# A change to a kernel

A Trainium2 kernel in Tile. Each change is traced through the code before it is run; then its result is given, and at the end why.

## The inputs

From the reference program:

~~~python
D_MODEL = 1024
BATCH = 1
SEQ = 1024
DEPTH = 1
D_MIX = D_MODEL
GLA_WIDTH = D_MIX // 2
S5_WIDTH = D_MIX - GLA_WIDTH
GLA_HEADS = 4
GLA_DV = GLA_WIDTH // GLA_HEADS
GLA_DK = GLA_DV // 2
GLA_LOWRANK = 16
GLA_TAU = 16.0
GLA_CHUNK = 64
S5_CH = 16
S5_GROUPS = S5_WIDTH // S5_CH
S5_STATE = 64
DT_MIN = 1e-3
DT_MAX = 1e-1
N_EXPERTS = 32
TOP_K = 4
D_FF = D_MODEL
SWIGLU_ALPHA = 1.702
SWIGLU_LIMIT = 7.0
MOE_BLOCK = 128
EPS = 1e-6
Q_COLS = GLA_HEADS * GLA_DK
K_COLS = GLA_HEADS * GLA_DK
V_COLS = GLA_WIDTH
G_COLS = GLA_WIDTH
A_COLS = GLA_LOWRANK
U_COLS = S5_WIDTH
N_IN = Q_COLS + K_COLS + V_COLS + G_COLS + A_COLS + U_COLS
SPLITS = [Q_COLS, Q_COLS + K_COLS, Q_COLS + K_COLS + V_COLS, Q_COLS + K_COLS + V_COLS + G_COLS,
          Q_COLS + K_COLS + V_COLS + G_COLS + A_COLS]
kernel_name = "hymba_gla_s5_moe_block"
~~~

The reference program's inputs, by name, type and shape:

~~~text
x: float32 [1, 1024, 1024]
c: float32 [1, 1024]
ada_w: float32 [1, 1024, 6144]
ada_b: float32 [1, 6144]
mix_pre_g: float32 [1, 1024]
mix_post_g: float32 [1, 1024]
ffn_pre_g: float32 [1, 1024]
ffn_post_g: float32 [1, 1024]
w_in: float32 [1, 1024, 2064]
w_alpha: float32 [1, 16, 256]
b_alpha: float32 [1, 256]
gla_norm_g: float32 [1, 128]
s5_lambda_re: float32 [1, 32, 64]
s5_lambda_im: float32 [1, 32, 64]
s5_log_dt: float32 [1, 32]
s5_b_re: float32 [1, 32, 64, 16]
s5_b_im: float32 [1, 32, 64, 16]
s5_c_re: float32 [1, 32, 16, 64]
s5_c_im: float32 [1, 32, 16, 64]
s5_d: float32 [1, 32, 16]
s5_glu_w: float32 [1, 512, 512]
s5_glu_b: float32 [1, 512]
w_out: float32 [1, 1024, 1024]
router_w: float32 [1, 1024, 32]
router_b: float32 [1, 32]
exp_w_gu: float32 [1, 32, 1024, 2048]
exp_b_gu: float32 [1, 32, 2048]
exp_w_down: float32 [1, 32, 1024, 1024]
exp_b_down: float32 [1, 32, 1024]
~~~

## The kernel

This version passes the check below. Parts that the changes do not touch are left out, as marked.

~~~python
from contextlib import ExitStack
import math
import numpy as np
import concourse.bass as bass
import concourse.tile as tile
from concourse import mybir
from concourse.bass import ds
from concourse._compat import with_exitstack
F32 = mybir.dt.float32
F32R = mybir.dt.float32r
F16 = mybir.dt.float16
I32 = mybir.dt.int32
U32 = mybir.dt.uint32
AF = mybir.ActivationFunctionType
OP = mybir.AluOpType
# ... lines 16 to 25 left out
LOOK = 3.0
# ... lines 27 to 37 left out
def hybrid_layer_kernel(ctx: ExitStack, tc: tile.TileContext, I, out, dbg=None):
    nc = tc.nc
    V, A, P, PE, SP = nc.vector, nc.scalar, nc.gpsimd, nc.tensor, nc.sync
    sb = ctx.enter_context(tc.tile_pool(name="sb", bufs=1))
    dr = ctx.enter_context(tc.tile_pool(name="dr", bufs=1, space=DRAM))
# ... lines 43 to 47 left out
    def slot(tag, dt=F32):
        n = int(SLOT_KB[tag[0]] * 256)
        return sb.tile([128, n], dt, name=tag, tag=tag)
    def carve(base, kb, *dims):
        n = 1
        for d in dims:
            n *= d
        o = int(round(kb * 256))
        v = base[:, o:o + n]
        if len(dims) == 2:
            v = v.rearrange("p (a b) -> p a b", a=dims[0])
        elif len(dims) == 3:
            v = v.rearrange("p (a b c) -> p a b c", a=dims[0], b=dims[1])
        return v
    def view(kb, *dims, dt=F32):
        n = 1
        for d in dims:
            n *= d
        o = int(round(kb * 256))
        w = n if dt in (F32, F32R, I32, U32) else n // 2
        assert o + w <= int(SBKB * 256), (kb, dims)
        v = S[:, o:o + w]
        if dt != F32:
            v = v.bitcast(dt)
        if len(dims) == 2:
            v = v.rearrange("p (a b) -> p a b", a=dims[0])
        elif len(dims) == 3:
            v = v.rearrange("p (a b c) -> p a b c", a=dims[0], b=dims[1])
        elif len(dims) == 4:
            v = v.rearrange("p (a b c d) -> p a b c d", a=dims[0], b=dims[1], c=dims[2])
        return v
    class Ring:
# ... lines 80 to 82 left out
        def next(self):
            self.i += 1
            return self.v[self.i % len(self.v)]
    small_at = [68.5]
    def small(*dims, dt=F32):
        n = 1
        for d in dims:
            n *= d
        kb = small_at[0]
        small_at[0] += n / 256
        return view(kb, *dims, dt=dt)
# ... lines 94 to 105 left out
    def add(o, a, b, e=None):
# ... lines 107 to 109 left out
    def ts(o, a, s1, op0, s2=None, op1=None, e=None):
        if op1 is None:
            (e or V).tensor_scalar(o, a, s1, None, op0=op0)
        else:
            (e or V).tensor_scalar(o, a, s1, s2, op0=op0, op1=op1)
    def stt(o, a, s, b, op0, op1, **kw):
        V.scalar_tensor_tensor(o, a, s, b, op0=op0, op1=op1, **kw)
    def bc(ap, axis, n):
        u = ap.unsqueeze(axis)
        shape = list(u.shape)
        shape[axis] = n
        return u.to_broadcast(shape)
    def copyA(o, i, scale=None):
        if scale is None:
            A.activation(o, i, AF.Copy)
        else:
# ... lines 126 to 151 stand in the diff
    def vec(us):
        busy[0] = max(busy[0], now[0]) + us
# ... lines 154 to 161 stand in the diff
    jp = view(TB, 128).bitcast(I32)
    P.iota(jp, pattern=[[1, 128]], base=0, channel_multiplier=-1)
    ones = small(128)
    V.memset(ones, 1.0)
    ts(ident, jp, 0.0, OP.is_equal)
    gmask = small(128)
    ts(gmask, jp, 0.0, OP.is_ge)
    V.memset(gmask[0:64, 64:128], 0.0)
    before16, ones16 = small(64).bitcast(F16), small(64).bitcast(F16)
    ts(before16, jp, 0.0, OP.is_gt)
    V.memset(ones16, 1.0)
    xap = I["x"][0]
    R0, R1, R2, R3 = 0, 16, 32, 48
    C0, C1, E2, E3 = slot("C0"), slot("C1"), slot("E2"), slot("E3")
    FB = {t_: slot(t_, F32R) for t_ in ("B0", "B1")}
    HN = [slot(f"A{k}", F32R) for k in range(8)]
    crow = view(TB + 0.5, 128)
    vecs = view(TB + 1, 128)
    v2 = view(TB + 1.5, 128)
    ld = view(TB + 2, 2)
    ada_r = Ring([R1 + 8, R1 + 12, R3 + 8, R3 + 12], 1024)
    SP.dma_start(crow[0:8], I["c"][0].rearrange("(a b) -> a b", b=128))
    A.dma_start(v2[0:16], I["s5_lambda_re"][0].rearrange("(a b) p -> a (b p)", b=2))
    A.dma_start(v2[16:32], I["s5_lambda_im"][0].rearrange("(a b) p -> a (b p)", b=2))
    A.dma_start(ld[32:48], I["s5_log_dt"][0].rearrange("(a b) -> a b", b=2))
    braw = [carve(C0, i, 16, 16) for i in range(2)]
    for i, nm in enumerate(("s5_b_re", "s5_b_im")):
        a_ = I[nm]
        A.dma_start(braw[i], bass.AP(tensor=a_.tensor, offset=a_.offset, ap=[[16, 128], [2048, 16], [1, 16]]))
    craw = [carve(C0, 2 + 2 * i, 4, 128) for i in range(2)]
    for i, nm in enumerate(("s5_c_re", "s5_c_im")):
        a_ = I[nm]
        for dup in range(2):
            P.dma_start(craw[i][:, :, dup * 64:dup * 64 + 64],
                        bass.AP(tensor=a_.tensor, offset=a_.offset, ap=[[64, 128], [8192, 4], [1, 64]]))
    dmat = view(R0 + 4, 32, 16)
    P.dma_start(dmat.rearrange("p g h -> p (g h)"), rows_bcast(I["s5_d"], 512))
    small_mix = small_at[0]
    walpha = small(256)
    P.memset(walpha, 0.0)
    for i in range(2):
        P.dma_start(walpha[16 * i:16 * i + 16], I["w_alpha"][0])
    rwt = small(8, 32)
    P.dma_start(rwt, I["router_w"][0].rearrange("(k p) e -> p k e", p=128))
    rbb, rb2, rwc = small(32), small(32), small(32)
    rw2 = walpha.rearrange("p (k e) -> p k e", k=8)
    P.dma_start(rbb, rows_bcast(I["router_b"], 32))
    cs, vt = small(8), small(24)
    p0 = trb(24)
    PE.transpose(p0[:, 0:8], crow[0:8], ident[0:8, 0:8])
    A.activation(cs, p0[:, 0:8], AF.Silu)
    w_st = [view(R3, 8, 256), view(R3 + 8, 8, 256)]
    w_cols = [1552, 1808, 256, 0, 512, None, 768, 1024, 1280]
    wst_of = [w_st[int(i == 1)] for i in range(9)]
    def fetch(i):
        if w_cols[i] is None:
            SP.dma_start(view(R3, 4, 512), I["s5_glu_w"][0].rearrange("(k p) c -> p k c", p=128))
        else:
            SP.dma_start(wst_of[i], I["w_in"][0, :, w_cols[i]:w_cols[i] + 256].rearrange("(k p) c -> p k c", p=128))
    def ada_row(i, mod_c):
        o = [mmb(512), mmb(512)]
        for k in range(8):
            st = ada_r.next()
            SP.dma_start(st, I["ada_w"][0, k * 128:(k + 1) * 128, i * 1024:(i + 1) * 1024])
            for h in range(2):
                PE.matmul(o[h][0:1], cs[:, k:k + 1], st[:, 512 * h:512 * h + 512], start=(k == 0), stop=(k == 7))
# ... lines 228 to 236 left out
    def rsqrt(r, v, t, h):
# ... lines 238 to 241 left out
        for _ in range(3):
            if list(v.shape)[1] == 1:
                stt(t, r, r, h, OP.mult, OP.mult)
# ... lines 245 to 247 left out
            stt(r, t, 1.5, r, OP.add, OP.mult)
# ... lines 249 to 252 left out
    G = [[view(R1 + 8 * hf + 4 * i, 16, 64) for i in range(2)] for hf in range(2)]
    rot = [[carve(E2, 4 * i, 8, 128) for i in range(2)], [carve(E3, 4 * i, 8, 128) for i in range(2)]]
# ... lines 255 to 257 left out
    Y_d = dr.tile([512, 8, 128], F32, name="Y_d")
    U16 = view(R2, 32, 128)
    u8a = [small(16), small(16)]
    def cmul(o, x, y, t, neg_im=False, e=None):
# ... lines 262 to 266 left out
        if neg_im:
            stt(o[1], t[0], -1.0, t[1], OP.mult, OP.subtract)
        else:
            add(o[1], t[0], t[1], e)
    def s5_prep():
# ... lines 272 to 282 left out
        def exp_poly(o, x):
# ... lines 284 to 288 left out
            yield stt(r, k, -hi, x, OP.mult, OP.add)
            yield stt(r, k, -lo, r, OP.mult, OP.add)
            yield ts(e, k, 127.0, OP.add, 8388608.0, OP.mult)
            yield ts(p, r, 1.0 / 5040.0, OP.mult)
            for c_ in (1 / 720.0, 1 / 120.0, 1 / 24.0, 1 / 6.0, 0.5, 1.0):
                yield stt(p, p, c_, r, OP.add, OP.mult)
            yield stt(o, p, 1.0, e.bitcast(F32), OP.add, OP.mult)
        def poly(o, z, cf, last):
            yield ts(o, z, cf[0], OP.mult)
            for c_ in cf[1:]:
                yield stt(o, o, c_, z, OP.add, OP.mult)
            yield last()
        def weave(*gs):
            gs = list(gs)
            while gs:
                for g in list(gs):
                    if next(g, StopIteration) is StopIteration:
                        gs.remove(g)
# ... lines 307 to 313 left out
        def reduce_angle():
# ... lines 315 to 319 left out
            yield stt(rr, kk, -c1, lidt, OP.mult, OP.add)
            yield stt(rr, kk, -c2, rr, OP.mult, OP.add)
            yield stt(rr, kk, -c3, rr, OP.mult, OP.add)
# ... lines 323 to 327 left out
        weave(poly(sn, zz, [sg / f(n_) for n_, sg in ((13, 1), (11, -1), (9, 1), (7, -1), (5, 1), (3, -1))],
                   lambda: stt(sn, sn, 1.0, rr, OP.add, OP.mult)),
# ... lines 330 to 332 left out
        stt(sin1, sn, 2.0, co, OP.mult, OP.mult)
        stt(t0_, sn, -2.0, sn, OP.mult, OP.mult)
# ... lines 335 to 373 left out
        tb = [carve(C0, 6 + i, 16, 16) for i in range(2)]
        cmul(bb, braw, [bc(fr, 2, 16), bc(fi, 2, 16)], tb)
        yield "v", 3.5
    def s5_rot():
        for hf in range(2):
            for i in range(2):
                P.memset(rot[hf][i][:, :, 0:1], 1.0 - i)
        wk, wn, t16 = u8a, [small(16), small(16)], [small(16), small(16)]
        n = 1
        while n < 128:
            for hf in range(2):
                tr4 = [carve(C1, 2 * i, 8, n) for i in range(2)]
                gl = slice(8 * hf, 8 * hf + 8)
                ro = rot[hf]
                cmul([ro[i][:, :, n:2 * n] for i in range(2)], [ro[i][:, :, 0:n] for i in range(2)],
                     [bc(wk[i][:, gl], 2, n) for i in range(2)], tr4, e=P)
            if 2 * n < 128:
                cmul(wn, wk, wk, t16, e=P)
# ... lines 392 to 401 left out
    def s5_g(hs):
        for h8 in hs:
            gs = slice(2 * h8, 2 * h8 + 2)
            gt = [view(R0 + 10 + i, 2, 8, 16) for i in range(2)]
            tg = [view(R0 + 12 + i, 2, 8, 16) for i in range(2)]
            pas = [bc(pa[i][:, 0:8, gs].rearrange("p s g -> p g s"), 3, 16) for i in range(2)]
            cmul(gt, pas, [bc(bb[i][:, gs], 2, 8) for i in range(2)], tg)
            yield "v", 2.1
            yield "sync", 0.3
            for i in range(2):
                pt = trb(2, 128)
                for q in range(2):
                    PE.transpose(pt[:, q], gt[i][:, q].rearrange("p s h -> p (s h)"), ident)
# ... lines 415 to 420 stand in the diff
        mul(dmat, dmat, bc(eye16, 1, 32))
        V.memset(kr[:, :, 0:8], 0.0)
        repz = [[view(R0 + 10 + 2 * g2 + i, 2, 8, 16) for i in range(2)] for g2 in range(2)]
        for g2 in range(2):
            for i in range(2):
                V.memset(repz[g2][i], 0.0)
        yield "v", 1.5
        for s8 in range(8):
            gs = slice(2 * s8, 2 * s8 + 2)
            ca = [view(TB + 1.125 * i, 2, 9, 16) for i in range(2)]
            tg = [view(TB + 2.25 + 1.125 * i, 2, 9, 16) for i in range(2)]
# ... lines 432 to 440 left out
            yield "sync", 0.8
            for g2 in range(2):
                pk = axb(2, 128)
                for gp in range(2):
                    for i in range(2):
                        PE.matmul(pk[:, gp], repz[g2][i][:, gp].rearrange("p s h -> p (s h)"),
                                  ca[i][:, gp, 0:8].rearrange("p d h -> p (d h)"), start=(i == 0), stop=(i == 1))
                copyA(kr.rearrange("p (a b) d h -> p a b (d h)", b=2)[:, :, g2, 128:256], pk)
            yield "pe", 1.8
            yield "lag", 0.6
            add(kr[:, :, 8], kr[:, :, 8], dmat[:, 4 * s8:4 * s8 + 4])
# ... lines 452 to 457 stand in the diff
        zr, zi, r1, r2 = (carve(C1, 2 * i, 4, 128) for i in range(4))
        for g2 in range(2):
            V.memset(XY[hf][g2][:, :, 0:1], 0.0)
        for q in range(2):
            gl = slice(4 * q, 4 * q + 4)
            dps = [axb(4, 128), axb(4, 128)]
            for j in range(4):
                for i in range(2):
                    for g2 in range(2):
                        g = 2 * (4 * q + j) + g2
                        PE.matmul(dps[i][64 * g2:64 * g2 + 64, j], G[hf][i][:, g], U16[:, 16 * hf + g], start=True, stop=True)
            yield "pe", 2.3
            yield "lag", 0.3
# ... lines 471 to 495 left out
    T8, C8 = ([carve(t_, o, 8, 128) for t_ in (E2, E3)] for o in (0, 4))
    def load_tc(Q):
        g8 = slice(8 * Q, 8 * Q + 8)
        SP.dma_start(T8[Q % 2], T_d[:, g8].rearrange("p g t h -> p g (t h)"))
        SP.dma_start(C8[Q % 2], CA_d[:, g8])
    def s5_outs():
        y8 = [C1[:, 1024 * i:1024 * i + 1024].rearrange("p (a b c) -> p a b c", a=4, b=2)
              for i in range(2)]
        load_tc(1)
        yield "lag", 2.0
        for Q in range(4):
            hf = Q // 2
            for g2 in range(2):
                yp = axb(4, 128)
                for j in range(4):
                    gl = 2 * j + g2
                    PE.matmul(yp[:, j], T8[Q % 2][:, gl], U16[:, 8 * Q + gl], start=True, stop=False)
# ... lines 513 to 525 stand in the diff
        for _ in range(n):
            try:
                next(gen)
            except StopIteration:
                return
    rows = [ada_row(1, mod[:, 8:16]), ada_row(0, mod[:, 0:8])]
    take(rows[0], 3)
    SP.dma_start(vecs[0:16], I["ada_b"][0, 0:2048].rearrange("(a b) -> a b", b=128))
    SP.dma_start(vecs[16:24], I["mix_pre_g"][0].rearrange("(a b) -> a b", b=128))
    vecs2 = view(TB + 2.5, 128)
    for nm, r_, n in (("s5_glu_b", 0, 4), ("b_alpha", 4, 2), ("gla_norm_g", 6, 1)):
        P.dma_start(vecs2[r_:r_ + n], I[nm][0].rearrange("(a b) -> a b", b=128))
# ... lines 538 to 558 left out
    X0, X1 = slot("E0"), slot("E1")
    xa = [view(R2 + 4 * b, 1024) for b in range(4)] + [carve(X0, 0, 1024), carve(X0, 4, 1024), carve(X1, 0, 1024),
                                                       carve(X1, 4, 1024)]
# ... lines 562 to 564 left out
    def conv(i, src=None):
        hi, lo = (FB[t_] for t_ in (("B0", "B1") if i % 2 == 0 else ("E0", "E1")))
        hi, lo = carve(hi, 0, 8, 256), carve(lo, 0, 8, 256)
        src = wst_of[i] if src is None else src
# ... lines 569 to 578 left out
    stt(a1, mod[:, 8:16], 1.0, vt[:, 16:24], OP.add, OP.mult)
# ... lines 580 to 582 left out
    SP.dma_start(aw_st, I["w_in"][0, :, 1536:1552].rearrange("(k p) c -> p k c", p=128))
# ... lines 584 to 586 left out
    hx_r = [view(TB, 512), view(TB + 2, 512)]
# ... lines 588 to 590 left out
    def x_half(q):
        c4 = slice(4 * q, 4 * q + 4)
        for b in range(4 * q, 4 * q + 4):
            A.activation(view(TB, 1024), xa[b], AF.Square, accum_out=sst[:, b:b + 1])
# ... lines 595 to 646 left out
    now[0] = busy[0] = 36.0
# ... lines 648 to 652 left out
    for t_ in ("E0", "E1"):
        FB[t_] = slot(t_, F32R)
# ... lines 655 to 662 left out
    zt, linit = view(R3 + 8, 512), view(R3 + 10, LS // 4, 2).bitcast(I32)
    V.memset(zt, 0.0)
    P.memset(linit, 0)
    P.iota(linit[:, :, 0], pattern=[[1, LS // 4]], base=0, channel_multiplier=LS // 4)
    ts(linit[:, :, 0], linit[:, :, 0], 127, OP.bitwise_and, T, OP.bitwise_or)
    for q in range(2):
        P.dma_start(hn2_d[T:NR, 512 * q:512 * q + 512], zt)
    for b in range(NR // 128):
        for q in range(2):
            P.dma_start(ff_d[q][128 * b:128 * b + 128], zt)
    P.dma_start(L_d.rearrange("(p j) c -> p (j c)", p=128), linit.rearrange("p j c -> p (j c)"))
    background(g_a, now[0])
# ... lines 675 to 679 left out
    for half in range(2):
        u_tile(1, 0, half)
        if half == 0:
            conv(2)
            fetch(3)
            finish(g_a)
            st_a = s5_states(0)
            background(st_a, now[0] + 5.0)
            background(g_b, now[0])
        u_tile(1, 1, half)
    finish(g_b)
    g_ca, st_b = s5_ca(), s5_states(1)
    def in_turn(*g_):
        for g in g_:
            yield from g
    g_s5 = in_turn(g_ca, st_b)
    background(g_s5, now[0])
    load_u(1)
    finish(st_a)
    bcum = view(R1, 2, 1024)
    kT, qT = view(R3 + 8, 2, 1024), view(R0, 2, 1024)
    V.memset(bcum[:, 1], 0.0)
    e2 = carve(E2, 0, 2, 1024)
# ... lines 703 to 721 left out
        vec(1.2)
    A.activation(e2, e2, AF.Exp, scale=-1.0)
    A.activation(e2, e2, AF.Ln, bias=1.0)
    m64 = carve(E2, 0, 1024)
    dec = small(2, 16)
    def gates():
        for c in range(2):
            sub(bcum[:, c], bcum[:, c], e2[:, c])
            yield "v", 1.2
        P.memset(m64, 1.0)
        P.memset(m64.rearrange("p (n j) -> p n j", j=64)[:, :, 0:1], 0.0)
# ... lines 733 to 738 stand in the diff
    acc, ada4 = view(R1 + 8, 512), [view(R1 + 10 + 2 * i, 512) for i in range(3)]
    def ada_rest():
        for i in range(2, 6):
            for h in range(2):
                for k in range(8):
# ... lines 744 to 754 stand in the diff
                A.dma_start(RW_d[0, 8 * (i - 2) + 4 * h:8 * (i - 2) + 4 * h + 4].rearrange("a b -> (a b)"), acc[0:1])
# ... lines 756 to 762 stand in the diff
        for nm, r_ in (("mix_post_g", 0), ("ffn_pre_g", 16), ("ffn_post_g", 24)):
            SP.dma_start(rg1[r_:r_ + 8], I[nm][0].rearrange("(a b) -> a b", b=128))
        P.iota(pcol, pattern=[[1, 1]], base=0, channel_multiplier=1, allow_small_or_imprecise_dtypes=True)
        ts(radd[:, 0:1], pcol, 16.0, OP.is_ge)
        ts(radd[:, 1:2], pcol, 24.0, OP.is_lt)
        mul(radd[:, 0:1], radd[:, 0:1], radd[:, 1:2])
        yield "lag", 5.0
        stt(rw1[0:32], rw1[0:32], radd[0:32, 0:1], rb1[0:32], OP.add, OP.add)
        mul(rw1[0:32], rw1[0:32], rg1[0:32])
        SP.dma_start(RW_d[1], rw1[0:32])
        yield "v", 0.6
        yield "sync", 0.3
        pt = trb(32)
        PE.transpose(pt, rw1[0:32], ident[0:32, 0:32])
        V.tensor_copy(rwc, pt)
        mul(rw2, rwt, bc(rwc[:, 16:24], 2, 32))
        yield "v", 0.5
        yield "sync", 0.3
        pb = trb(32)
        for k in range(8):
            PE.matmul(pb, rwc[:, 8 + k:9 + k].to_broadcast([128, 128]), rwt[:, k], start=(k == 0), stop=(k == 7))
        add(rb2, rbb, pb)
        yield "pe", 1.8
        yield "v", 0.2
    def qk_tile(i, dst, j, half):
        o = tile_T(i, j, half)
        copyA(dst[:, j, 512 * half:512 * half + 512], o)
    for j in range(2):
        for half in range(2):
            qk_tile(2, kT, j, half)
            if (j, half) == (0, 1):
                conv(3)
                fetch(4)
# ... lines 796 to 802 stand in the diff
            qk_tile(3, qT, j, half)
            if (j, half) == (0, 1):
                conv(4)
# ... lines 806 to 817 stand in the diff
            yield "v", 1.2
    v_p = [view(R0 + 8, 8, 256)]
    og_p = []
    def tok_pair(i, b2):
        hi, lo = wparts[i]
        o = mmb(2, 256)
        for b in range(2):
            bs = slice(128 * (2 * b2 + b), 128 * (2 * b2 + b) + 128)
            n = 0
            for k in range(8):
                for a_, w_ in ((hnh, hi), (hnh, lo), (hnl, hi)):
# ... lines 829 to 835 left out
    def og_pair(p, i, b2):
        A.activation(og_p[p][:, 2 * b2:2 * b2 + 2], tok_pair(i, b2), AF.Silu)
    g_yp = y_parts()
    background(g_yp, now[0])
# ... lines 840 to 844 left out
    finish(g_yp)
    gwh, gwl = (w_.rearrange("p a b -> p (a b)").rearrange("p (a b) -> p a b", a=4) for w_ in wparts[5])
    sg_r = [view(TB, 512), view(TB + 2, 512)]
    for half in range(2):
        cols = slice(512 * half, 512 * half + 512)
        for c in range(4):
            o = mmb(512)
            n = 0
            for k in range(4):
                for a_, b_ in ((gwh, yh), (gwh, yl), (gwl, yh)):
                    PE.matmul(o, a_[:, k, 128 * c:128 * c + 128], b_[k][:, cols], start=(n == 0), stop=(n == 11))
                    n += 1
            sg = sg_r[c % 2]
            A.activation(sg, o, AF.Sigmoid, bias=glub[:, c:c + 1])
            mul(yT[c][:, cols], sg, yT[c][:, cols])
            vec(0.6)
            spend(2.6)
            if (half, c) == (0, 2):
                conv(6)
                fetch(7)
    C0, C1, E2, E3 = slot("C0"), slot("C1"), slot("E2"), slot("E3")
    v_p.append(carve(C0, 0, 8, 256))
# ... lines 867 to 872 stand in the diff
        sub(kend[p].rearrange("p (n j) -> p n j", j=64), bc(b3[:, :, 63], 2, 64), b3)
        A.activation(GT[p], bcum[:, p], AF.Exp, scale=1.0 / 16)
        yield "v", 1.2
        A.activation(kend[p], kend[p], AF.Exp, scale=1.0 / 16)
        A.activation(bcum[:, p], bcum[:, p], AF.Exp, scale=-1.0 / 16)
        yield "lag", 1.0
        stt(qT[:, p], qT[:, p], 0.125, GT[p], OP.mult, OP.mult)
        yield "v", 1.2
        mul(kend[p], kend[p], kT[:, p])
# ... lines 882 to 887 stand in the diff
    junk = view(TB + 4, 128)
    rv, rg, rt, rh = small(2, 16), small(2, 16), small(2, 16), small(2, 16)
    gt_ = [t_.rearrange("p (a b) -> p a b", a=8) for t_ in GT]
    QZ, SC = ([[t_[:, o + 2 * i:o + 2 * i + 2] for i in range(2)] for t_ in gt_] for o in (0, 4))
    def gla_init(p):
        V.memset(Sr[p][0], 0.0)
        for i in range(2):
            V.memset(QZ[p][i], 0.0)
            V.memset(ktz[p][i], 0.0)
    def gla_block(p, blk):
        qz, scs, kz, S_ = QZ[p][blk % 2], SC[p][blk % 2], ktz[p][blk % 2], Sr[p]
# ... lines 899 to 903 left out
        yield "lag", 1.4
# ... lines 905 to 921 left out
        for c in range(nc_):
# ... lines 923 to 925 left out
            else:
                stt(S_[(n + 1) % 4], S_[n % 4], dec[:, p, n:n + 1], dp[:, c], OP.mult, OP.add)
        yield "pe", 0.55
        yield "v", 0.45
        yield "sync", 1.0
        o = axb(2, 128)
        for hh in range(2):
            PE.matmul(o[:, hh], scs[:, hh], vb[:, hh], start=True, stop=False)
            for c in range(2):
                PE.matmul(o[64 * c:64 * c + 64, hh], qz[:, hh, 64 * c:64 * c + 64], S_[(2 * blk + c) % 4], start=False,
                          stop=True)
        for hh in range(2):
            A.activation(junk, o[:, hh], AF.Square, accum_out=rv[:, p, 2 * blk + hh:2 * blk + hh + 1])
# ... lines 939 to 944 stand in the diff
            if nxt < 8 and len(live) < 2 and (not live or live[-1][1] >= 6):
                live.append([gla_block(p, nxt), 0])
                nxt += 1
            lags = []
            for g in list(live):
                try:
                    r_ = next(g[0])
                except StopIteration:
                    live.remove(g)
                    continue
                g[1] += 1
                if r_[0] in ("lag", "sync"):
                    lags.append(r_)
                else:
                    yield r_
            if lags:
                kinds = [r_[0] for r_ in lags]
                yield "sync" if "sync" in kinds else "lag", max(r_[1] for r_ in lags) / (2 if len(live) > 1 else 1)
    def gla_norm(p):
        ts(rv[:, p], rv[:, p], 1.0 / 128, OP.mult, EPS, OP.add)
        rsqrt(rg[:, p], rv[:, p], rt[:, p], rh[:, p])
        yield "v", 1.6
    def gate(p, blks):
        for blk in blks:
            ob, vb = (t_[p][:, blk].rearrange("p (h d) -> p h d", h=2) for t_ in (og_p, v_p))
            for hh in range(2):
                n = 2 * blk + hh
                stt(ob[:, hh], vb[:, hh], rg[:, p, n:n + 1], ob[:, hh], OP.mult, OP.mult)
            yield "v", 0.4
    cath, catl = hnh, hnl
    def cat_gla(p, half):
        for hh in range(2):
            h = 2 * p + hh
            pt = trb(4, 128)
            for b in range(4):
                PE.transpose(pt[:, b], og_p[p][:, 4 * half + b, 128 * hh:128 * hh + 128], ident)
# ... lines 981 to 983 left out
    def cat_s5(c, half):
        src = yT[c].rearrange("p (t n) -> p n t", t=8)[:, 64 * half:64 * half + 64]
# ... lines 986 to 989 left out
    wo_st = [view(R3, 1024), view(R3 + 4, 1024)]
    wo_ks = [4, 5, 6, 7, 0, 1, 2, 3]
    def wo_load(i):
        if i < 8:
            SP.dma_start(wo_st[i % 2], I["w_out"][0, 128 * wo_ks[i]:128 * wo_ks[i] + 128])
    def wo_conv(i, tag):
        t_ = FB[tag] if tag in FB else slot(tag, F32R)
        k, st = wo_ks[i], wo_st[i % 2]
        woh[k], wol[k] = t_[:, 0:1024], t_[:, 1024:2048]
        if k < 4:
            copyA(woh[k], st, scale=glag)
            stt(wol[k], st, glag, woh[k].bitcast(F32), OP.mult, OP.subtract)
        else:
            copyA(woh[k], st)
            sub(wol[k], st, woh[k].bitcast(F32))
        wo_load(i + 2)
    def wo_first():
# ... lines 1007 to 1022 stand in the diff
        og_pair(0, 7, b2)
        if b2 == 1:
            conv(8)
# ... lines 1026 to 1035 stand in the diff
            finish(g_1, g_wo)
            wo_conv(3, "E3")
            vec(1.2)
    finish()
    for c in range(4):
        cat_s5(c, 0)
    cat_gla(0, 0)
    g_g1 = gate(1, range(8))
    def out_products(blks, oo, ks):
        for hfs in ((0, 1),) if len(blks) > 1 else ((0,), (1,)):
            for k in ks:
                for blk, o_ in zip(blks, oo):
                    bs = slice(128 * blk, 128 * blk + 128)
                    for hf in hfs:
                        cols = slice(512 * hf, 512 * hf + 512)
                        for n, (a_, w_) in enumerate(((cath, woh), (cath, wol), (catl, woh))):
# ... lines 1052 to 1056 left out
    wo_conv(4, "B0")
    out_products((0, 1), o2, [5])
    wo_conv(5, "B1")
# ... lines 1060 to 1065 left out
    wo_conv(6, "C1")
    out_products((0, 1), o2, [0])
    wo_conv(7, "C0")
    out_products((0, 1), o2, [1])
    cat_gla(1, 1)
    G1, G2, SH2 = view(R0 + 8, 1024), view(R0 + 12, 1024), view(R3 + 12, 1024)
    for dst, r_ in ((G1, 0), (G2, 16), (SH2, 8)):
        SP.dma_start(dst, bass.AP(tensor=RW_d.tensor, offset=RW_d[1, r_].offset, ap=[[0, 128], [1, 1024]]))
# ... lines 1074 to 1083 left out
    x_r = Ring([R0, R0 + 4, R3 + 8], 1024)
    h_r = Ring([R2, R2 + 4], 1024)
    n_r = Ring([R2 + 8, R2 + 12], 1024)
    nT_r = Ring([R3, R3 + 4], 8, 128)
    tmp_r = Ring([R1 + 6], 512)
    junk2 = view(R1 + 4, 512)
    jnk = view(R1, 1024)
    small_router = small_at[0]
    iota_e = small(32)
    P.iota(iota_e, pattern=[[1, 32]], base=0, channel_multiplier=0, allow_small_or_imprecise_dtypes=True)
    tok0 = small(1, dt=I32)
    P.iota(tok0, pattern=[[1, 1]], base=0, channel_multiplier=1)
    ecol, k128, capr = small(1), small(8), small(32)
    for r in range(NE):
        P.memset(capr[:, r:r + 1], float(CAPS[r]))
    P.iota(ecol, pattern=[[1, 1]], base=0, channel_multiplier=1, allow_small_or_imprecise_dtypes=True)
    P.iota(k128, pattern=[[128, 8]], base=0, channel_multiplier=0, allow_small_or_imprecise_dtypes=True)
# ... lines 1101 to 1111 left out
    logits_dbg = view(TB + 1, 8, 32) if dbg else None
    routed = [0]
    def load_x(blk):
        xt = x_r.next()
        SP.dma_start(xt, xap[128 * blk:128 * blk + 128])
        return xt
    def route(blk, oo, xt):
        ht, nt, nT = h_r.next(), n_r.next(), nT_r.next()
# ... lines 1120 to 1123 left out
        yield "lag", 1.2
# ... lines 1125 to 1128 left out
        for hf in range(2):
            cols = slice(512 * hf, 512 * hf + 512)
            tm = tmp_r.next()
            stt(tm, oo[hf], rr2, G1[:, cols], OP.mult, OP.mult)
# ... lines 1133 to 1141 left out
        A.activation(jnk, ht, AF.Square, accum_out=s3_)
        yield "lag", 1.2
# ... lines 1144 to 1146 left out
        while routed[0] < blk:
            yield "lag", 0.3
# ... lines 1149 to 1151 left out
        stt(Lg, pl, rr3, rb2, OP.mult, OP.add)
# ... lines 1153 to 1179 left out
        stt(adi, xf, float(LS), adf, OP.mult, OP.add)
        if blk < 7:
            add(mcum, mcum, msk)
        for j in range(4):
            P.memset(spacer, 0.0)
            st_ = P.indirect_dma_start(out=L_d, out_offset=bass.IndirectOffsetOnAxis(ap=adi[:, j:j + 1], axis=0),
# ... lines 1186 to 1188 left out
            scat.append(st_)
# ... lines 1190 to 1193 left out
        for hf in range(2):
            cols = slice(512 * hf, 512 * hf + 512)
            stt(nt[:, cols], ht[:, cols], rr3, G2[:, cols], OP.mult, OP.mult)
# ... lines 1197 to 1199 left out
    now[0] = busy[0] = max(now[0], busy[0])
# ... lines 1201 to 1203 left out
    def falling_count():
        stt(krow, pc[:, 0:32], 64.0, iota_e, OP.mult, OP.subtract)
        stt(cnt[0:32, 1:2], pc[0:32, 32:33], 64.0, ecol[0:32], OP.mult, OP.subtract)
# ... lines 1207 to 1211 left out
        V.tensor_copy(cnt[0:32, 0:1], pc[0:32, 32:33])
        for i, c_ in enumerate((cnt[0:32, 0:1], ecol[0:32])):
            PE.matmul(pc[:, 96 + 32 * i:128 + 32 * i], c_.to_broadcast([32, 128]), pm[0:32], start=True, stop=True)
        V.tensor_copy(cr, pc[:, 96:160])
    routes = [route(blk, o2[blk], load_x(blk)) for blk in range(2)]
    for blk in range(2):
        background(routes[blk], now[0] + 5.0 * blk)
    for blk in range(2, 8):
        oo, xt = [mmb(512), axb(512)], load_x(blk)
        out_products((blk,), (oo,), [4, 5, 6, 7, 0, 1, 2, 3])
        finish(routes[blk - 2])
        if blk == 7:
# ... lines 1224 to 1237 stand in the diff
        nbt = view(63, 32, 8)
        if cap is None:
            V.tensor_copy(ov, cr[:, 0:32])
        else:
            sub(ov, cr[:, 0:32], cap)
        tt(V, nbt, bc(ov, 2, 8), bc(k128, 1, 32), OP.is_gt)
        V.tensor_reduce(nb, nbt, axis=AX.X, op=OP.add)
        V.tensor_tensor_scan(ov, ones[:, 0:32], nb, 0.0, OP.mult, OP.add)
        sub(starts, ov, nb)
        tt(V, om, starts, ecol.to_broadcast([128, 32]), OP.is_le)
        tt(V, nb, ov, ecol.to_broadcast([128, 32]), OP.is_gt)
        mul(om, om, nb)
        if cap is None:
            ts(starts, starts, -128.0, OP.mult)
        else:
            stt(starts, starts, -128.0, cap, OP.mult, OP.add)
# ... lines 1254 to 1257 left out
        stt(ent[:, 1:2], ecol, 128.0, ent[:, 1:2], OP.mult, OP.add)
# ... lines 1259 to 1266 left out
    e2, e3 = slot("E2"), slot("E3")
    bgu, bdn = carve(e3, 4, 16, 32), carve(e3, 6, 8, 32)
    SA = [slot(f"A{i}") for i in range(7)]
    ST = [carve(t_, 0, 8, 256) for t_ in SA]
    WH, WL = [], []
    for t_ in WT:
        WH.append(carve(t_, 0, 8, 128).bitcast(F16))
        WL.append(carve(t_, 4, 8, 128).bitcast(F16))
    NST, NWS = len(ST), len(WH)
    a7 = slot("A7")
    yt_r = [carve(a7, 2 * i, 512) for i in range(3)]
    gacc = carve(a7, 6, 500)
    V.memset(gacc, 0.0)
    sw_r = [(carve(t_, o, 512), carve(t_, o + 2, 512)) for t_, o in ((e2, 0), (e2, 4), (e3, 0))]
# ... lines 1281 to 1292 left out
    class Expert:
        pass
    ex = {}
    for g in GROUPS:
        at = 0
        for r in g:
            x = ex[r] = Expert()
            C = CAPS[r]
# ... lines 1301 to 1307 left out
    HH = [carve(SA[(len(ex) * 12 + i) % NST], 0, 2, 1024) for i in range(4)]
    GF = carve(SA[(len(ex) * 12 + 4) % NST], 0, 1024)
# ... lines 1310 to 1314 left out
    for gi, g in enumerate(GROUPS):
        for c in range(4):
            for r in g:
                for js in ([(0, 1)] if CAPS[r] <= 256 else [(0,), (1,)]):
                    units.append(("gu", ex[r], c, js, len(chunks)))
# ... lines 1320 to 1322 left out
        for r in g:
            for c in range(4):
                for js in ([(0, 1)] if CAPS[r] <= 256 else [(0,), (1,)]):
                    units.append(("dn", ex[r], c, js, len(chunks)))
                chunks.append((ex[r], "exp_w_down", 256 * c))
    def load_chunk(n):
        if n >= len(chunks):
# ... lines 1330 to 1332 left out
            elif i == 4:
                SP.dma_start(GF, bass.AP(tensor=RW_d.tensor, offset=RW_d[1, 24].offset, ap=[[0, 128], [1, 1024]]))
        else:
            x, name, col = chunks[n]
            SP.dma_start(ST[n % NST], I[name][0][ds(x.e, 1), :, col:col + 256].rearrange("o (k p) c -> p (o k) c", p=128))
    def split_chunk(n):
        st, wh, wl = ST[n % NST], WH[n % NWS], WL[n % NWS]
        i_ = A.activation(wh, st, AF.Copy, scale=WS)
        i_ = V.scalar_tensor_tensor(wl, st, WS, wh, op0=OP.mult, op1=OP.subtract, accum_out=acc_col())
    def xg_load(x, b, x_=None):
        cb = min(128, x.C - 128 * b)
        x_ = xg_r.next() if x_ is None else x_
        P.indirect_dma_start(out=x_[0:cb], out_offset=None, in_=hn2_d,
                             in_offset=bass.IndirectOffsetOnAxis(ap=x.lt[0:cb, b, 0:1], axis=0))
        return x, b, cb, x_
    def xg_split(x, b, cb, x_):
        for hf in range(2):
# ... lines 1350 to 1354 left out
            stt(x.xl[o_], pt[:, :, 0:cb], XS, x.xh[o_], OP.mult, OP.subtract, accum_out=acc_col())
# ... lines 1356 to 1367 left out
    def run_unit(kind, x, c, js, n):
        C, nj = x.C, len(js)
        if kind == "gu":
# ... lines 1371 to 1377 left out
            def first():
# ... lines 1379 to 1385 left out
                stt(gs[:, 0:nj * C], gs[:, 0:nj * C], G_MAX, u_[:, 0:nj * C], OP.min, OP.mult)
            def second():
                g3 = gs[:, 0:nj * C].rearrange("p (j c) -> p j c", j=nj)
                copyA(x.ah[:, f0:f0 + nj], g3, scale=XS)
                stt(x.al[:, f0:f0 + nj], g3, XS, x.ah[:, f0:f0 + nj], OP.mult, OP.subtract)
# ... lines 1391 to 1397 left out
        yT = yT_of[x.r]
        def first():
            for i, j in enumerate(js):
                i_ = A.activation(yT[:, 2 * (c % 2) + j], pd[:, i * C:i * C + C], AF.Identity,
# ... lines 1402 to 1404 left out
        return first, lambda: outs.append((x, c // 2, yT))
    n_yt = [0]
    def moe_out(lt, yT, cb, b, h):
# ... lines 1408 to 1410 left out
        for k in range(4):
            PE.transpose(pt[0:cb, k], yT[:, k, 128 * b:128 * b + cb], ident)
        copyA(yt[0:cb], pt[0:cb].rearrange("p a b -> p (a b)"), scale=lt[0:cb, b, 1:2].bitcast(F32))
        P.indirect_dma_start(out=ff_d[h], out_offset=bass.IndirectOffsetOnAxis(ap=lt[0:cb, b, 0:1], axis=0),
                             in_=yt[0:cb], in_offset=None, compute_op=OP.add)
    def biases():
        for src, n, dst in ((bg_, 16, bgu), (bd_, 8, bdn)):
# ... lines 1418 to 1441 left out
    for i, u in enumerate(units):
# ... lines 1443 to 1453 left out
        if rest:
            rest[0]()
            if rest[1]:
                late.append(rest[1])
        need = u[4] + (2 if u[0] == "gu" else 1) - 1
        while n_split < len(chunks) and n_split <= (max(done + NWS, need) if i > 1 else need + 2):
# ... lines 1460 to 1467 left out
        elif 3 <= i < 3 + 2 * len(tables):
# ... lines 1469 to 1471 left out
        if u[0] == "dn":
            if todo:
                n_dn += 1
                while n_todo < len(todo) and n_todo * 14 < n_dn * len(todo):
                    xg_split(*sp_[n_todo])
                    if n_todo + 3 < len(todo):
                        sp_.append(xg_load(*todo[n_todo + 3]))
                    n_todo += 1
        if outs and (len(outs) > 1 or u[1] is not outs[0][0] or u[2] // 2 != outs[0][1]):
            x, h, yT = outs.pop(0)
            for b in range(x.NB):
                moe_out(x.lt, yT, min(128, x.C - 128 * b), b, h)
        if todo and i + 1 < len(units) and units[i + 1][0] == "gu":
            while n_todo < len(todo):
                xg_split(*sp_[n_todo])
                if n_todo + 3 < len(todo):
                    sp_.append(xg_load(*todo[n_todo + 3]))
# ... lines 1489 to 1498 left out
    stt(otab[0:1, 0:129], otf[0:1, 1], bad[0:1, 0:1], otf[0:1, 0], OP.mult, OP.add)
# ... lines 1500 to 1502 left out
    for x, h, yT in outs:
        for b in range(x.NB):
            moe_out(x.lt, yT, min(128, x.C - 128 * b), b, h)
# ... lines 1506 to 1512 left out
    SF = [carve(t_, 0, 8, 256) for t_ in WT]
    def float_block(e, lt, bias):
        C = 128
        x_, xT, aT = xg_r.next(), view(0, 8, C), view(4, 8, C)
        P.indirect_dma_start(out=x_, out_offset=None, in_=hn2_d,
# ... lines 1518 to 1523 left out
        for c in range(4):
            for q in range(2):
                SP.dma_start(SF[q + 2 * (c % 2)], I["exp_w_gu"][0][ds(e, 1), :, 1024 * q + 256 * c:1024 * q + 256 * c + 256]
                             .rearrange("o (k p) c -> p (o k) c", p=128))
            for j in range(2):
# ... lines 1529 to 1538 left out
                stt(aT[:, f_], g_, G_MAX, u_, OP.min, OP.mult)
        for c in range(4):
            yT = view(Y0 + 2 * (c // 2), 4, C)
            st = SF[4 + c % 2]
            SP.dma_start(st, I["exp_w_down"][0][ds(e, 1), :, 256 * c:256 * c + 256]
                         .rearrange("o (k p) c -> p (o k) c", p=128))
            for j in range(2):
                pd = mm_bank()[:, 0:C]
                for k in range(8):
                    PE.matmul(pd, st[:, k, 128 * j:128 * j + 128], aT[:, k], start=(k == 0), stop=(k == 7))
                A.activation(yT[:, 2 * (c % 2) + j], pd, AF.Identity, bias=bias[16 + 2 * c + j])
            if c % 2:
                moe_out(lt, yT, 128, 0, c // 2)
    ltf = small(1, 2, dt=I32)
    with tc.For_i(0, nov, 1) as it:
# ... lines 1554 to 1557 left out
        SP.dma_start(braw2[0:16], I["exp_b_gu"][0][ds(e, 1)].rearrange("o (a b) -> (o a) b", b=128))
        SP.dma_start(braw2[16:24], I["exp_b_down"][0][ds(e, 1)].rearrange("o (a b) -> (o a) b", b=128))
# ... lines 1560 to 1566 left out
    jf = carve(WT[4], 4, 1024)
# ... lines 1568 to 1572 left out
    ss, rr = carve(WT[5], 0, 8), carve(WT[5], 1, 8)
    tv, th = carve(WT[5], 2, 8), carve(WT[5], 3, 8)
    for b_, e_ in ((0, 2), (2, 8)):
# ... lines 1576 to 1580 left out
        for n in range(b_, e_):
            f_ = ft[n // 2][:, n % 2]
            stt(f_, f_, rr[:, n:n + 1], GF, OP.mult, OP.mult)
            add(f_, f_, HH[n // 2][:, n % 2], P if n in (0, 2, 4, 6) else V)
            SP.dma_start(out[0, 128 * n:128 * n + 128], f_)
_INS = ["x", "c", "ada_w", "ada_b", "mix_pre_g", "mix_post_g", "ffn_pre_g", "ffn_post_g", "w_in", "w_alpha", "b_alpha",
        "gla_norm_g", "s5_lambda_re", "s5_lambda_im", "s5_log_dt", "s5_b_re", "s5_b_im", "s5_c_re", "s5_c_im", "s5_d",
        "s5_glu_w", "s5_glu_b", "w_out", "router_w", "router_b", "exp_w_gu", "exp_b_gu", "exp_w_down", "exp_b_down"]
# ... lines 1589 to 1602 left out
~~~

## The check

Each version is built for the chip and then run in the instruction-level simulator with its race detector on. The run must end, and the outputs must be finite and agree with the reference within bounds. A version can fail by a data race, a semaphore race, a deadlock, NaN or inf, wrong values, a read of memory that it has not written, or a refusal by the build. The simulator fills memory that was never written with NaN and refuses most reads of bytes that still belong to an earlier tile. Tile gives a tile its slot at its first write; tiles of one tag take their slots in the order in which the code first writes them, while other ready work may be reordered; a deadlock over slots is found when the kernel is built.

## Change 1, to the kernel above

~~~diff
--- before.py
+++ after.py
@@ -126,26 +126,28 @@
             A.activation(o, i, AF.Copy, scale=scale)
     now, busy = [0.0], [0.0]
     gens = []
+    def step(g):
+        try:
+            k_, us = next(g[0])
+        except StopIteration:
+            gens.remove(g)
+            return False
+        if k_ == "v":
+            busy[0] = max(busy[0], now[0]) + us
+        elif k_ == "pe":
+            now[0] += us
+        elif k_ == "sync":
+            g[1] = max(now[0], busy[0]) + us
+        else:
+            g[1] = now[0] + us
+        return True
     def pump():
         go = True
         while go:
             go = False
             for g in list(gens):
-                while g[1] <= now[0] and busy[0] < now[0] + LOOK:
-                    try:
-                        k_, us = next(g[0])
-                    except StopIteration:
-                        gens.remove(g)
-                        break
+                while g[1] <= now[0] and busy[0] < now[0] + LOOK and step(g):
                     go = True
-                    if k_ == "v":
-                        busy[0] = max(busy[0], now[0]) + us
-                    elif k_ == "pe":
-                        now[0] += us
-                    elif k_ == "sync":
-                        g[1] = max(now[0], busy[0]) + us
-                    else:
-                        g[1] = now[0] + us
     def spend(us):
         now[0] += us
         pump()
@@ -154,8 +156,12 @@
     def background(gen, at=0.0):
         gens.append([gen, at])
     def finish(*which):
-        while gens and (not which or any(g[0] in which for g in gens)):
-            now[0] = max(now[0] + 0.1, 0)
+        for w in which:
+            for g in [g for g in gens if g[0] is w]:
+                while step(g):
+                    pass
+        while gens and not which:
+            now[0] += 0.1
             pump()
     TB = 64
     ident = small(128)
@@ -415,6 +421,7 @@
                 copyA(G[h8 // 4][i][:, 4 * (h8 % 4):4 * (h8 % 4) + 4].rearrange("p (a b) c -> p a (b c)", b=2), pt)
             yield "pe", 0.45
     kr = view(R0 + 6, 4, 16, 16)
+    ca_n = [0]
     def s5_ca():
         eye16 = small(16)
         V.tensor_reduce(eye16, ident.rearrange("p (s h) -> p h s", h=16), axis=AX.X, op=OP.add)
@@ -452,6 +459,7 @@
             for s_ in range(8):
                 SP.dma_start(T_d[16 * s_:16 * s_ + 16, 4 * s8:4 * s8 + 4].rearrange("p g t h -> p g (t h)"),
                              kr[16 * s_:16 * s_ + 16, :, 1 + s_:9 + s_].rearrange("p g d h -> p g (d h)"))
+            ca_n[0] += 1
             yield "v", 0.2
     XY = [[carve(C0, 0, 8, 128), carve(C0, 4, 8, 128)], [view(R0 + 8, 8, 128), view(R0 + 12, 8, 128)]]
     def s5_states(hf):
@@ -513,13 +521,14 @@
                     PE.matmul(yp[:, j], C8[Q % 2][:, gl], XY[hf][g2][:, 4 * (Q % 2) + j], start=False, stop=True)
                 A.activation(y8[Q % 2][:, :, g2], yp, AF.Gelu_apprx_tanh)
                 yield "pe", 1.8
-            if Q < 2:
-                load_tc(Q + 2)
             for t_ in range(8):
                 A.dma_start(bass.AP(tensor=Y_d.tensor, offset=Y_d.offset + Q * 128 * 1024 + t_ * 128,
                                     ap=[[1024, 16], [16384, 8], [1, 128]]),
                             y8[Q % 2][16 * t_:16 * t_ + 16].rearrange("p a b n -> p (a b) n"))
-            yield "lag", 2.0 if Q % 2 == 0 else 4.0
+            yield "lag", 1.5
+            if Q < 2:
+                load_tc(Q + 2)
+            yield "lag", 1.0 if Q == 0 else 3.0
     mod = small(16)
     prep = s5_prep()
     def take(gen, n=1):
@@ -733,6 +742,8 @@
         for c in range(2):
             V.tensor_tensor_scan(bcum[:, c], m64, bcum[:, c], 0.0, OP.mult, OP.add)
             yield "v", 1.2
+        while ca_n[0] < 2:
+            yield "lag", 0.5
         load_tc(0)
     g_gate = gates()
     background(g_gate, now[0] + 4.5)
@@ -744,11 +755,12 @@
                     st = ada4[k % 3]
                     SP.dma_start(st, I["ada_w"][0, k * 128:(k + 1) * 128, i * 1024 + 512 * h:i * 1024 + 512 * h + 512])
                     if k == 0:
-                        ts(acc, st, cs[:, 0:1], OP.mult)
+                        ts(acc, st, cs[:, 0:1], OP.mult, e=P)
                     else:
-                        stt(acc, st, cs[:, k:k + 1], acc, OP.mult, OP.add)
-                    yield "v", 0.65
-                yield "sync", 4.0
+                        P.scalar_tensor_tensor(acc, st, cs[:, k:k + 1], acc, op0=OP.mult, op1=OP.add)
+                    if k == 3:
+                        yield "lag", 5.0
+                yield "lag", 7.0
                 pr_ = trb(512)
                 PE.matmul(pr_[0:1], ones[:, 0:1], acc, start=True, stop=True)
                 copyA(acc[0:1], pr_[0:1])
@@ -756,7 +768,7 @@
                 yield "pe", 0.9
                 yield "lag", 2.0
     def ada_rows():
-        rw1, rb1, rg1, radd, pcol = view(TB, 128), view(TB + 0.5, 128), view(TB + 1, 128), small(2), small(1)
+        rw1, rb1, rg1, radd, pcol = view(R1 + 10, 128), view(R1 + 10.5, 128), view(R1 + 11, 128), small(2), small(1)
         SP.dma_start(rw1[0:32], RW_d[0])
         SP.dma_start(rb1[0:32], I["ada_b"][0, 2048:6144].rearrange("(a b) -> a b", b=128))
         V.memset(rg1, 1.0)
@@ -796,7 +808,7 @@
     finish(g_gate, g_s5)
     g_y = s5_outs()
     background(g_y, now[0])
-    g_ada = ada_rest()
+    g_ada = in_turn(ada_rest(), ada_rows())
     background(g_ada, now[0])
     for j in range(2):
         for half in range(2):
@@ -806,12 +818,13 @@
                 fetch(5)
     finish(g_y)
     yT = [view(R2 + 4 * c, 1024) for c in range(4)]
-    for c in range(4):
-        SP.dma_start(yT[c], Y_d[128 * c:128 * c + 128].rearrange("p t n -> p (t n)"))
     Yr = [slot(t_, F32R) for t_ in ("C0", "C1", "E2", "E3")]
     yh, yl = ([t_[:, 1024 * i:1024 * i + 1024] for t_ in Yr] for i in range(2))
     def y_parts():
-        yield "lag", 5.0
+        yield "lag", 2.0
+        for c in range(4):
+            SP.dma_start(yT[c], Y_d[128 * c:128 * c + 128].rearrange("p t n -> p (t n)"))
+        yield "lag", 3.5
         for c in range(4):
             copyA(yh[c], yT[c])
             sub(yl[c], yT[c], yh[c].bitcast(F32))
@@ -867,6 +880,7 @@
     og_p += [carve(C1, 0, 8, 256), view(R1 + 8, 8, 256)]
     kend = [carve(E2, 0, 1024), kT[:, 0]]
     GT = [E2[:, 1024:2048], E3[:, 0:1024]]
+    decayed = []
     def decays(p):
         b3 = bcum[:, p].rearrange("p (n j) -> p n j", j=64)
         A.activation(dec[:, p], b3[:, :, 63], AF.Exp, scale=1.0 / 16)
@@ -882,6 +896,7 @@
         yield "v", 1.2
         mul(bcum[:, p], bcum[:, p], kT[:, p])
         yield "v", 1.2
+        decayed.append(p)
         yield "sync", 0.5
     Sr = [[view(TB + 2 + 0.5 * i, 128) for i in range(4)], [carve(E3, 6 + 0.5 * i, 128) for i in range(4)]]
     ktz = [[view(TB + i, 2, 128) for i in range(2)], [carve(E3, 4 + i, 2, 128) for i in range(2)]]
@@ -939,6 +954,8 @@
         copyA(vb, o)
         yield "pe", 1.0
     def gla(p):
+        while p not in decayed:
+            yield "lag", 0.5
         nxt, live = 0, []
         gla_init(p)
         while nxt < 8 or live:
@@ -1007,16 +1024,13 @@
         for i, tag in enumerate(("E0", "E1", "E2")):
             wo_conv(i, tag)
             yield "v", 1.2
-    d_01 = in_turn(decays(0), decays(1))
-    background(d_01, now[0])
+    g_0 = in_turn(decays(0), decays(1), gla(0), gla_norm(0))
+    background(g_0, now[0])
     for b2 in range(4):
         v_pair(1, 6, b2)
         if b2 == 1:
             conv(7)
             fetch(8)
-            finish(d_01)
-            g_0 = in_turn(gla(0), gla_norm(0))
-            background(g_0, now[0])
     g_1 = in_turn(gla(1), gla_norm(1))
     background(g_1, now[0])
     for b2 in range(4):
@@ -1026,10 +1040,9 @@
             wo_load(0)
             wo_load(1)
     finish(g_0, g_ada)
-    g_g0, g_wo, g_rw = gate(0, range(8)), wo_first(), ada_rows()
+    g_g0, g_wo = gate(0, range(8)), wo_first()
     background(g_g0, now[0])
     background(g_wo, now[0] + 2.0)
-    background(g_rw, now[0] + 6.0)
     for b2 in range(4):
         og_pair(1, 8, b2)
         if b2 == 2:
@@ -1224,14 +1237,14 @@
             pc = axb(160)
         routes.append(route(blk, oo, xt))
         background(routes[blk], now[0])
+    WT = [slot(tg_) for tg_ in ("B0", "B1", "C0", "C1", "E0", "E1")]
+    bg_, bd_ = carve(WT[4], 0, 2048), carve(WT[5], 0, 1024)
+    SP.dma_start(bg_[0:32], I["exp_b_gu"][0])
+    SP.dma_start(bd_[0:32], I["exp_b_down"][0])
     finish()
     if dbg:
         dbg("logits", logits_dbg); dbg("L", L_d); dbg("hn2", hn2_d); dbg("h", h_d)
     small_at[0] = small_mix
-    WT = [slot(tg_) for tg_ in ("B0", "B1", "C0", "C1", "E0", "E1")]
-    bg_, bd_ = carve(WT[4], 0, 2048), carve(WT[5], 0, 1024)
-    SP.dma_start(bg_[0:32], I["exp_b_gu"][0])
-    SP.dma_start(bd_[0:32], I["exp_b_down"][0])
     otf = small(2, 129)
     ov, nb, starts, jf_, om, ent = small(32), small(32), small(32), small(1), small(32), small(2)
     def overflow_table(i, cap):
~~~

### Trace

1. Hunks in order.
- `step(g)` is factored out of `pump`. `finish(*which)` now steps only the named generators, one after another. The no-argument form still pumps.
- `ca_n` counts finished `s8` trips of `s5_ca`, and `gates` polls it before `load_tc(0)`.
- `s5_outs` issues `load_tc(Q + 2)` after the Y_d stores and a lag.
- `ada_rest` moves its multiply-adds to P. `ada_rows` moves scratch from TB to R1+10, R1+10.5 and R1+11, and is chained behind `ada_rest` in `g_ada`.
- The yT loads move into `y_parts`.
- `decayed` gates `gla(p)`; `g_0` becomes decays(0), decays(1), gla(0), gla_norm(0). `g_rw` disappears.
- The WT slots (B0, B1, C0, C1, E0, E1) and the two bias DMAs move ahead of the last `finish()`.

2. `pump` equivalence. The old inner loop took `next`, applied the time rule and set `go`. The new one does the same through `step`, which returns False after `gens.remove(g)`. A generator that ends no longer leaves `go` altered on its last call, as before with `break`. The scheduling rule is unchanged.

3. `finish(w)` with polling generators. Can a named generator poll for something only an unnamed or later-named one supplies? `while step(g): pass` would then spin for ever at build. There are four polls, three of them here.
- `while p not in decayed` in gla(0): `g_0` runs `decays(0)`, which appends 0, then `decays(1)`, before `gla(0)`. It closes inside itself.
- gla(1) polls for 1. `finish(g_0, g_ada)` runs before `finish(g_1, g_wo)`, so 1 is already in the list.
- `while routed[0] < blk` in `route`: at blk=2 `finish(routes[0])`, at 3 `finish(routes[1])`, at 7 `finish(routes[5])`. Each predecessor has ended. Routes 6 and 7 end in the pumping `finish()`.

4. The fourth poll, `while ca_n[0] < 2`, is named first in `finish(g_gate, g_s5)`, while the supplier is second. If `ca_n` were below 2 there, the build would never end. `g_s5` goes to the background before `load_u(1)`. Its printed costs per trip are sync 0.8, pe 1.8, lag 0.6 and v 0.2, plus a hidden cmul part, so about 5 to 6 µs, and two trips about 12 µs after the first 1.5. Against that stand the gate-input work, a further 4.5 µs before `g_gate` may start, and four `qk_tile(2, ...)` calls. If these use the 24-product pattern at 512 columns, they take near 5 µs each, so 20 µs. The `spend` inside `tile_T` is left out. The margin is probably ample, though not provable from printed lines.

5. Data behind `load_tc(0)`. It reads T_d and CA_d groups 0..7. Trip `s8` stores T_d groups 4*s8..4*s8+3, so trips 0 and 1 cover 0..7, and `ca_n[0] += 1` follows the stores. The destination is E2 0..8 KB, where `e2` and `m64` live. Both scans that read `m64` precede it in the generator. rot[0] also sits there, but `finish(st_a)` came earlier, and st_b uses rot[1] in E3. No read of unwritten DRAM arises.

6. `s5_outs`. Q=0 uses T8[0], stores, lags, then loads Q=2 into T8[0]. Q=1 uses T8[1], then loads Q=3. Q=2 finds its data already requested, and Q=3 loads nothing. The matmuls reading T8[0] stand before the overwrite in program order, so the tracked dependency orders them.

7. `ada_rest` on P. Operands are `acc` (R1+8), `st` (R1+10/12/14) and `cs`, all SBUF, fp32, with a [128,1] scalar. The Trainium skill's GPSIMD reference bars only PSUM. P never touches `pr_`; `copyA` evacuates it on A. The method `P.scalar_tensor_tensor` is new in the printed code, where `stt` always names V. The Trainium skill does not say whether the Pool form is refused. Consecutive P instructions read `acc` on the partitions they wrote, and the dependencies are tracked. Ring k%3 gives slots 0,1,2,0,1,2,0,1, then k=0 reuses slot 0 after its k=6 reader. The overwrite waits on that reader.

8. `ada_rows` scratch. R1+10..11.5 overlaps `ada4[0]`, whose last reader is the final k=6. The chain puts `ada_rows` after it. og_p[1] covers R1+8..16 and is first written by `og_pair(1, 8, b2)`, after `finish(g_0, g_ada)`. bcum holds R1..R1+8 only. RW_d[0] rows 0..31 come from i=2..5 and h=0..1, four rows each, so 32. `rw2` aliases `walpha`, whose gate use ends before `g_ada` begins. `radd` and `pcol` add the same small bytes as before. The move away from TB is needed, since ktz[0] now may be live.

9. `y_parts`. yT at R2 is loaded after a lag, then `copyA(yh[c], yT[c])`. Every later yT reader follows `finish(g_yp)`. U16 in R2 had its last reader in `g_y`, already finished. Y_d stores precede the reads in code order.

10. gla(0) started early. It needs v_p[0] (R0+8), filled before the GLU loop by lines left out around 840. sg_r at TB is dead by then. `gla_init(0)` clears QZ[0] in GT[0] (E2), after decays(0) used GT[0] for qT. kend[1] is kT[:, 0], written in decays(1) after decays(0) multiplied by it. conv(7) and conv(8) read w_st[0] (R3..R3+8), clear of kT at R3+8. The removed `finish(d_01)` thus guarded nothing but gla(0), now chained.

11. Slot succession. wo_conv(2, "E2") runs in `g_wo`, created after `finish(g_0, ...)`. g_1 touches E3 and kT, never old E2. wo_conv(3, "E3") follows `finish(g_1, g_wo)`. No access to a superseded tile is visible.

12. WT before `finish()`. The first new writes are to E0 and E1. Their old tiles are wo_conv 0 and 1 weights, read by `out_products`, all issued by then. Routes 6 and 7 work on x_r, h_r, n_r, tmp_r and G1/G2 views. Those PE reads do not depend on later SP transfers, so no cycle forms. The small-area reset stays after `finish()`, so route scalars are safe. B0..C1 are written only later.

13. PSUM in the router loop. `finish(routes[blk-2])` no longer advances `routes[blk-1]`, and it can leave `busy` far above `now`. Could oo of an old block be reused before its reads are written? The guaranteed completion order (blk-3 ended at allocation) is the same as before, and routes read `oo` early, with about 10 µs of products between. The ring depth is left out, so a small doubt stays.

14. Weighing. No certain fault was found. The riskiest new access is `load_tc(0)` reading T_d, closed by `while ca_n[0] < 2`; the remaining doubts are the spin of that poll under `finish`, the Pool multiply-add, and PSUM reuse. The forecast is a pass, with a hang as the next most likely result.

Verdict before the run: it passes the check (chance of passing: 75 in 100).

### Result

The version was refused by the build.

~~~text
ValueError: I-1754: Engine Pool is invalid for TensorScalarPtr instruction. Must be DVE. A scalar_tensor_tensor runs only on the Vector engine (DVE), and the compiler refuses the program. Use nc.vector.scalar_tensor_tensor
  line 149, in pump: while g[1] <= now[0] and busy[0] < now[0] + LOOK and step(g):
  line 131, in step: k_, us = next(g[0])
  line 703, in in_turn: yield from g
  line 760, in ada_rest: P.scalar_tensor_tensor(acc, st, cs[:, k:k + 1], acc, op0=OP.mult, op1=OP.add)
~~~

## Trying a fix

The message says that the build refuses a scalar_tensor_tensor on Pool: that instruction runs only on the Vector engine. In `ada_rest`, k=0 builds `ts(acc, st, cs[:, 0:1], OP.mult, e=P)`, an ordinary tensor_scalar. At k=1 the else branch calls `P.scalar_tensor_tensor(acc, st, cs[:, k:k + 1], acc, ...)`, and the build stops there. Change 1 set this off when it replaced `stt`, which always names V. A repair that keeps the move to P has to supply the same sum from instructions that Pool has. Returning to `stt` would build too, but would undo the move to P. Scaling `st` in place and then adding it to `acc` keeps the move and needs no further buffer. No other printed line issues this instruction on P.

~~~diff
--- before.py
+++ after.py
@@ -758,5 +758,6 @@
                         ts(acc, st, cs[:, 0:1], OP.mult, e=P)
                     else:
-                        P.scalar_tensor_tensor(acc, st, cs[:, k:k + 1], acc, op0=OP.mult, op1=OP.add)
+                        ts(st, st, cs[:, k:k + 1], OP.mult, e=P)
+                        add(acc, acc, st, P)
                     if k == 3:
                         yield "lag", 5.0
~~~

Both forms are already in use on P: `ts` at k=0 and `add` with P at other lines. `st` is dead after its term, and its next load waits for the add, so the in-place product is safe. The error arose after `finish(g_gate, g_s5)`, so the `ca_n` poll did end. What remains is what the refusal hid, among it the early `gla(0)`, the new scratch of `ada_rows`, PSUM rotation in the router and the early `WT` slots. A pass is more likely than not. Chance of passing: 80 in 100.

The patched version passed the check.

The pass confirms that the Pool `tensor_scalar` and add build together, and that nothing the refusal had hidden fails the check; the patched version was not run on a chip. The patch cures the fault for the check and keeps the multiply-adds on P. It gives up the fused form: each trip with k from 1 to 7 now issues two Pool instructions, and `st` is overwritten. No other place needs mending.

## Why change 1 failed

Whether an engine may run an instruction depends on the opcode as well as on the operands. Legal operands, here fp32 tiles in SBUF and a [128,1] scalar, do not make the fused multiply-add a Pool instruction. The rule comes from the build's message. Before the change both the multiply at k=0 and the fused form went through helpers that default to or always call `V`, so the question never arose.

On a chip. The build refuses this version, so no program exists and nothing reaches a chip.

The trace in hindsight. Step 7 went wrong. It noticed the deciding point, "The method `P.scalar_tensor_tensor` is new in the printed code, where `stt` always names V", then left it as a doubt. Fp32 SBUF operands and the PSUM ban do not establish that an opcode exists on Pool. Step 14 carried the point on as one doubt among three, forecast a pass and ranked a hang next, so its forecast was wrong too.

The printed code gave a strong hint. `ts` and `add` take an engine argument, while `stt` has none. Inside `cmul`, which is called with `e=P`, the ordinary branch passes `e` to `add`, but the `neg_im` branch calls `stt` with no engine. The hint falls short of the rule, which the message states.

Step 4's feared endless poll did not occur: `ada_rest` is created after `finish(g_gate, g_s5)`, so that call had returned. Step 13's PSUM doubt was not reached in the refused run; the patched version leaves the router loop as it is and passes. Step 10 says that the removed `finish(d_01)` "guarded nothing but gla(0)", which is too narrow: it also ended `decays(1)` before `g_1` was created, so it guarded gla(1) too. The poll `while p not in decayed` takes over that part, as step 3 had seen, so the slip did not matter here.

To carry over. When a change moves an instruction from Vector to Pool, check that this particular opcode is allowed on Pool, apart from its operands; `scalar_tensor_tensor` is not, while `tensor_scalar` followed by an add does the same sum there and passes.
